# A change to a kernel

A Trainium2 kernel in raw Bass. Each change is traced through the code before it is run; then its result is given, and at the end why.

## The inputs

From the reference program:

~~~python
D_MODEL = 1024
BATCH = 1
SEQ = 512
DEPTH = 2
DEC_BATCH = 1
DEC_SEQ = 64
PAST_LEN = 1024
CHUNK = 64
MIX = D_MODEL
A_HEADS = 8
A_KV_HEADS = 2
A_HEAD_DIM = (MIX // 2) // A_HEADS
WINDOW = 128
WINDOW_CHUNKS = WINDOW // CHUNK
ROPE_THETA = 500000.0
ROPE_DIM = A_HEAD_DIM // 4
M_HEADS = 4
M_HEAD_DIM = (MIX // 2) // M_HEADS
D_FF = 4 * D_MODEL
NORM_EPS = 1e-6
NEG = -1e30
A_Q = A_HEADS * A_HEAD_DIM
A_KV = A_KV_HEADS * A_HEAD_DIM
M_W = M_HEADS * M_HEAD_DIM
IN_COLS = A_Q + 2 * A_KV + 4 * M_W + 2 * M_HEADS
kernel_name = 'hymba_mlstm_swa_sink_streaming_step'
_drawn_inputs = setup_inputs
def setup_inputs(seed: int = 0) -> dict:
    key = jax.random.key(seed)
    ks = jax.random.split(key, 20)
    f32 = jnp.float32
    nrm = lambda k, s: jax.random.normal(k, s, dtype=f32)
    gate_b = jnp.concatenate([
        0.1 * nrm(ks[9], (DEPTH, M_HEADS)),
        jnp.linspace(3.0, 6.0, M_HEADS, dtype=f32)[None, :] + 0.1 * nrm(ks[10], (DEPTH, M_HEADS))], axis=-1)
    return {
        'x_prompt': nrm(ks[0], (BATCH, SEQ, D_MODEL)),
        'x_sample': nrm(ks[1], (DEC_BATCH, DEC_SEQ, D_MODEL)),
        'cache_k': nrm(ks[2], (DEPTH, DEC_BATCH, WINDOW, A_KV_HEADS, A_HEAD_DIM)),
        'cache_v': nrm(ks[3], (DEPTH, DEC_BATCH, WINDOW, A_KV_HEADS, A_HEAD_DIM)),
        'state_C': 0.1 * nrm(ks[4], (DEPTH, DEC_BATCH, M_HEADS, M_HEAD_DIM, M_HEAD_DIM)),
        'state_n': 0.1 * nrm(ks[5], (DEPTH, DEC_BATCH, M_HEADS, M_HEAD_DIM)),
        'state_m': 0.5 * nrm(ks[6], (DEPTH, DEC_BATCH, M_HEADS)),
        'norm1_g': 1.0 + 0.02 * nrm(ks[7], (DEPTH, D_MODEL)),
        'w_in': nrm(ks[8], (DEPTH, D_MODEL, IN_COLS)) * D_MODEL ** -0.5,
        'gate_b': gate_b,
        'attn_sink': 0.5 * nrm(ks[11], (DEPTH, A_HEADS)),
        'mnorm_g': 1.0 + 0.02 * nrm(ks[12], (DEPTH, M_W)),
        'w_out': nrm(ks[13], (DEPTH, MIX, D_MODEL)) * MIX ** -0.5,
        'norm2_g': 1.0 + 0.02 * nrm(ks[14], (DEPTH, D_MODEL)),
        'w_up': nrm(ks[15], (DEPTH, D_MODEL, D_FF)) * D_MODEL ** -0.5,
        'w_down': nrm(ks[16], (DEPTH, D_FF, D_MODEL)) * D_FF ** -0.5,
        'final_g': 1.0 + 0.02 * nrm(ks[17], (D_MODEL,)),
    }
def setup_inputs(seed=0):
    import zlib
    import numpy as np
    out = dict(_drawn_inputs(seed))
    spreads = {}
    factors = {'attn_sink': 8.0, 'mnorm_g': 5.29, 'final_g': 8.245, 'norm2_g': 2.972}
    for name, (base, spread) in spreads.items():
        noise = np.random.default_rng([zlib.crc32(name.encode()), seed]).standard_normal(out[name].shape)
        drawn = base * np.exp(spread * noise) if base else spread * noise
        out[name] = __import__('jax').numpy.asarray(drawn.astype(out[name].dtype))
    for name, factor in factors.items():
        out[name] = (out[name] * factor).astype(out[name].dtype)
    return out
~~~

## The kernel

This version passes the check below. Parts that the changes do not touch are left out, as marked.

~~~python
from contextlib import ExitStack
import concourse.bass as bass
from concourse import mybir
F32 = mybir.dt.float32
F32R = mybir.dt.float32r
ALU = mybir.AluOpType
ACT = mybir.ActivationFunctionType
AX = mybir.AxisListType
P = 128
DM = 1024
KT = DM // P
SEQ, DEC = 512, 64
T = SEQ + DEC
HALF = T // 2
DEPTH = 2
L = 64
NC = T // L
SAMPLE = NC - 1
NP = (NC + 1) // 2
WIN = 128
AH, AG, AD = 8, 2, 64
AJ = AH // AG
MH, MD = 4, 128
AQ, AKV, MW = AH * AD, AG * AD, MH * MD
COL_K, COL_V = AQ, AQ + AKV
COL_MQ = AQ + 2 * AKV
COL_MK, COL_MV, COL_MO = COL_MQ + MW, COL_MQ + 2 * MW, COL_MQ + 3 * MW
# ... lines 28 to 31 left out
EPS = 1e-6
# ... lines 33 to 35 left out
E_TOP, E_LOW = 1e30, 1e-36
# ... lines 37 to 46 left out
UP = GROUPS * KT // 2
C_ID, C_ONE, C_COS, C_SIN = 0, 128, 256, 832
# ... lines 49 to 54 stand in the diff
    c[:, C_ID:C_ID + P] = np.eye(P)
    c[:, C_ONE:C_ONE + P] = 1.0
# ... lines 57 to 82 left out
def hymba_step(nc, inputs, outs):
# ... lines 84 to 86 left out
    with ExitStack() as ctx:
        def sem(name):
            return ctx.enter_context(nc.semaphore(name))
        base = (nc.sbuf_base + 63) // 64 * 64
        top = [base]
        def place(name, shape, dt=F32, where=None):
            size = 4
            for n in shape[1:]:
                size *= n
            off = top[0] if where is None else where
            if where is None:
                top[0] += (size + 31) // 32 * 32
                assert top[0] <= nc.sbuf_usable_end, (name, top[0] - nc.sbuf_usable_end)
            return nc.alloc_sbuf_tensor_at(name, shape, dt, offset=off)
# ... lines 101 to 108 left out
        xl_off = hh_off - KT * T * 4
# ... lines 110 to 124 left out
        tmp = [place(f"tmp{i}", [P, T]) for i in range(3)]
# ... lines 126 to 130 left out
        mix = place("mix", [P, 2, T], where=tmp_off)
        t2f = mix[:, :, :].rearrange("p a (b t) -> p (a b) t", b=2)
# ... lines 133 to 139 stand in the diff
        gains = place("gains", [P, 56])
# ... lines 141 to 147 stand in the diff
        vwin = place("vwin", [P, NC, P])
# ... lines 149 to 152 left out
        prob = place("prob", [P, AJ, 2 * P], where=tmp_off)
        pT2 = place("pT2", [P, AJ * P], where=tmp_off + AJ * 2 * P * 4)
# ... lines 155 to 169 stand in the diff
        s34 = place("s34", [P, 4, 2 * P], where=arena + 2 * 4 * P * 4)
        xn = [place("xn_a", [P, 4, T], where=hh_off), place("xn_b", [P, 4, T], where=hl_off)]
        def row(i, q=0):
            return z[32 * q:32 * q + MH, 8 + i, :]
# ... lines 174 to 176 left out
        bi_c = [small[0:MH, 24 + l:25 + l] for l in range(DEPTH)]
# ... lines 178 to 183 stand in the diff
        psum = ctx.enter_context(nc.psum_tensor("psum", [P, 8, 512], F32))
# ... lines 185 to 218 left out
        s_gt, s_gtd = sem("s_gt"), sem("s_gtd")
# ... lines 220 to 233 stand in the diff
        s_xg, s_yt, s_yed, s_yea = sem("s_xg"), sem("s_yt"), sem("s_yed"), sem("s_yea")
# ... lines 235 to 262 left out
        def gate_pieces(c, i):
            done = []
# ... lines 265 to 284 left out
        def rows(p):
            return L if p == NP - 1 else P
        def pair_cols(p):
            return slice(p * P, p * P + rows(p))
        def old_state(p):
            return 2 if p == NP - 1 else (p - 1) % 2
# ... lines 291 to 303 left out
        def _(sp):
# ... lines 305 to 315 left out
            for l in range(DEPTH):
                for p in range(S_MLP // 2 + 1):
# ... lines 318 to 322 left out
                    dst = stage[:, n % 2, :]
# ... lines 324 to 329 left out
                    elif p in (2, 3):
                        d5 = dst.rearrange("p (k q g c) -> p k q g c", k=KT, q=2, g=AG)
                        for q in range(2):
                            for g in range(AG):
                                col = g * AJ * AD + (2 * (p - 2) + q) * AD
                                sp.dma_start(d5[:, :, q, g, :], w_in[l, :, col:col + AD].rearrange(
                                    "(k p) c -> p k c", p=P)).then_inc(s_ld[n % 2], 16)
                    elif p < 12:
                        col = COL_K if p == 1 else (COL_MK, COL_MQ, COL_MO, COL_MV)[(p - 4) // 2] + (p % 2) * 2 * P
# ... lines 339 to 376 left out
        def _(pool):
            chain = [0]
            def link(ins):
                chain[0] += 1
                ins.then_inc(s_pool, 1)
                pool.wait_ge(s_pool, chain[0])
            def squares(n):
# ... lines 384 to 386 left out
                for k in range(tiles):
# ... lines 388 to 390 left out
                    else:
                        link(nc.gpsimd.tensor_tensor(sqr[:], x[:, k, :], x[:, k, :], ALU.mult))
                        last = nc.gpsimd.tensor_tensor(ssum[:], ssum[:], sqr[:], ALU.add)
# ... lines 394 to 408 stand in the diff
            chain = [0]
            def link(ins):
                chain[0] += 1
                ins.then_inc(s_act, 1)
                act.wait_ge(s_act, chain[0])
            A = nc.scalar.activation
            zf = z[:, :, :].rearrange("p a t -> p (a t)")
            def split(g):
# ... lines 417 to 423 left out
                if s == 0:
                    act.wait_ge(s_gz, 2)
                    A(w_hi[:, g % 2, :].rearrange("p (k a b) -> p k a b", k=KT, b=32)[:, :, 0:2, 0:MH],
                      gate_raw(n), ACT.Copy).then_inc(s_hi, 1)
                    return
                k = KT if s < S_WOA or s >= S_MLP else 4
                A(w_hi[:, g % 2, :].rearrange("p (k c) -> p k c", k=k),
                  stage[:, n % 2, :].rearrange("p (k q c) -> p k q c", k=k, q=2)[:, :, (s + 1) % 2, :],
                  ACT.Copy).then_inc(s_hi, 1)
# ... lines 433 to 484 left out
            for l in range(DEPTH):
# ... lines 486 to 513 left out
                A(vwin[:, 4:8, :], psum[:, 6, :].rearrange("p (n c) -> p n c", n=4), ACT.Copy).then_inc(s_seta, 1)
# ... lines 515 to 520 left out
                def fill(kind, c, i):
                    for s in slots_done(kind, c, i):
                        split(g0 + s + 2)
                        if S_MO <= s < S_MV:
                            act.wait_ge(s_evac, TILES * l + s + 1)
                            A(z[:, 12 + s - S_MO, :], z[:, 12 + s - S_MO, :], ACT.Exp, scale=-1.0).then_inc(s_moe, 1)
                fill("s", 0, 0)
                for c in range(NC):
# ... lines 529 to 532 left out
                    for j in range(AJ):
                        A(prob[:, j, 0:nk], psum[:, 4 + j // 2, (j % 2) * (WIN + L):(j % 2) * (WIN + L) + nk], ACT.Exp,
                          bias=att_s[:, 4 + j:5 + j], scale=A_SCALE, accum_out=att_s[:, 8 + j:9 + j])
                    act.wait_ge(s_sn, a + 1)
# ... lines 537 to 544 stand in the diff
                        act.wait_ge(s_g4, l + 1)
                        with nc.allow_non_contiguous_dma(reason="four values"):
                            act.dma_start(p_m[l].rearrange("b h -> h b"), g9[0:MH, NP - 2:NP - 1]).then_inc(s_kvo, 16)
                            act.dma_start(s_m[l].rearrange("b h -> h b"), g9[0:MH, NP - 1:NP]).then_inc(s_kvo, 16)
                    fill("a", c, 0)
                    act.wait_ge(s_T, a + 1)
                    if nk > L:
                        A(pT1[:], psum[:, 6, :], ACT.Copy).then_inc(s_pt1, 1)
                    fill("a", c, 1)
                    act.wait_ge(s_pv, a + 1)
                    A(hid_h[:, 0:AJ, c * L:(c + 1) * L], psum[:, 6, 0:AJ * L].rearrange("p (j q) -> p j q", j=AJ),
                      ACT.Copy).then_inc(s_aoh, 1)
                    fill("a", c, 2)
                ch = lambda b, p: psum[:, b, 0:MH * rows(p)].rearrange("p (h t) -> p h t", h=MH)
                tt = lambda buf, p: buf[:, 0:MH * rows(p)].rearrange("p (h t) -> p h t", h=MH)
                def scores_exp(p):
                    r = rows(p)
                    act.wait_ge(s_e, NP * l + p + 1)
                    A(eexp[0:r, :, 0:r], ch(5, p)[0:r], ACT.Exp).then_inc(s_ex, 1)
# ... lines 564 to 570 stand in the diff
                act.wait_ge(s_kvo, 16 * 6 * (l + 1))
                scores_exp(0)
                token_major(0, ktok, s_tk, s_kev)
                fill("a", NC, 0)
                fill("p", 0, 0)
# ... lines 576 to 600 stand in the diff
                fill("m", NP, 0)
                act.wait_ge(s_co, 2 * (l + 1))
                for w, (co, no) in enumerate(((p_C, p_n), (s_C, s_n))):
                    act.dma_start(co[l, 0].rearrange("h v k -> v h k"),
                                  cout[:, w, :].rearrange("p (h k) -> p h k", h=MH)).then_inc(s_cno, 16)
# ... lines 606 to 608 left out
                def up_hi_raw(g, pi):
                    act.wait_ge(*up_loaded(l, g, pi))
                    A(w_tile(w_hi, slot_m), raw_of(pi)[:, :, 0:P], ACT.Copy).then_inc(s_uh, 1)
                def up_hi_s21(u, n=3):
                    act.wait_ge(s_su, 4 * u + n)
                    A(w_tile(w_hi, slot_m + 1), s21[:].rearrange("p a k c -> p (a k) c"), ACT.Copy).then_inc(s_uh, 1)
                def up_hi_s34(u):
                    act.wait_ge(s_su, 4 * u + 4)
                    A(xh[:, 0:4, HALF:HALF + 2 * P], s34[:], ACT.Copy).then_inc(s_uh, 1)
                def up_hi_a22(pi):
                    A(w6_h[:], raw_of(pi)[:, 4:8, P:2 * P], ACT.Copy).then_inc(s_uh, 1)
                def down_hi(g, i):
                    act.wait_ge(*down_loaded(l, g, i))
                    A(w_tile(w_hi, slot_m + i), tile_raw(i), ACT.Copy).then_inc(s_hi, 1)
                def even_tile(u, pi):
# ... lines 624 to 626 left out
                    A(mix[:, 0, :], mix[:, 0, :], ACT.Square).then_inc(s_ev, 1)
                    act.wait_ge(s_ev, 2 * u + 2)
                    A(hid_h[:, 2 * pi, :], mix[:, 0, :], ACT.Copy).then_inc(s_hidh, 1)
# ... lines 630 to 767 left out
            def last_factor(half):
                lo, hi = ((0, 2), (2, 5))[half]
                part = lambda at: att_s[:, at + lo:at + hi]
# ... lines 771 to 776 left out
            def last_columns(t, n, bank):
                m = P if t < 4 else DEC
                act.wait_ge(s_yt, n)
                A(zf[0:m, t * DM + 512:(t + 1) * DM], psum[0:m, bank, :], ACT.Copy,
                  scale=att_s[0:m, t:t + 1]).then_inc(s_yea, 1)
# ... lines 782 to 800 left out
        def _(dve):
            chain = [0]
            def link(ins):
                chain[0] += 1
                ins.then_inc(s_dve, 1)
                dve.wait_ge(s_dve, chain[0])
            V = nc.vector
            f = lambda ap: ap.bitcast(F32)
            def split(g):
# ... lines 810 to 821 left out
                V.tensor_tensor(pick(w_lo), src, f(pick(w_hi)), ALU.subtract).then_inc(s_lo, 1)
            def norm_tile(n, k):
                dve.wait_ge(s_xh, KT * n + k + 1)
                V.scalar_tensor_tensor(xl[:, k, :], x[:, k, :], gain(n, k), f(xh[:, k, :]),
                                       ALU.mult, ALU.subtract).then_inc(s_xl, 1)
# ... lines 827 to 835 left out
            V.memset(eps_col, EPS).then_inc(s_gain, 1)
            V.memset(small[:, 1:2], 0.0).then_inc(s_fa, 2)
            V.memset(small[:, 2:3], 0.0).then_inc(s_fd, 2)
            V.memset(small[:, 3:4], 0.0).then_inc(s_fc, 2)
# ... lines 840 to 846 stand in the diff
            def copy_x(k):
# ... lines 848 to 894 left out
            for l in range(DEPTH):
# ... lines 896 to 911 left out
                def gates_scaled():
# ... lines 913 to 916 left out
                    else:
                        dve.wait_ge(s_tile, t0 + 1)
                        V.tensor_tensor(two(row(0)), a0[0:MH], two(rms[0:MH, :]), ALU.mult)
                        V.tensor_tensor(two(row(1, 1)), a0[32:32 + MH], two(rms[32:32 + MH, :]), ALU.mult).then_inc(s_evac, 1)
# ... lines 921 to 930 left out
                else:
# ... lines 932 to 937 stand in the diff
                for j in range(AJ):
                    rotary(l, S_AQ + j, qT[:, j, :])
                    split(g0 + S_AQ + j + 2)
                by_pair = lambda r: (r[:, 0:SEQ].rearrange("p (c t) -> p c t", c=NP - 1),
                                     r[:, SEQ:T].rearrange("p (c t) -> p c t", c=1))
                last_of = lambda v: v[:, :, v.shape[2] - 1:v.shape[2]]
                col = lambda i: tuple(g9[0:MH, 16 * i + a:16 * i + b].rearrange("p (c o) -> p c o", o=1)
# ... lines 945 to 959 left out
                def gates_exponents():
                    if l:
                        dve.wait_ge(s_kvo, 16 * 6 * l)
                    for m, big, b in zip(col(0), by_pair(row(6)), by_pair(row(2))):
                        ins = V.tensor_tensor(m, last_of(big), last_of(b), ALU.add)
                    link(ins)
# ... lines 966 to 973 stand in the diff
                    ins.then_inc(s_g2, 1)
                def gates_score_rows():
                    V.tensor_scalar(ncr[0:MH, :], row(6), -1.0, None, ALU.mult)
                    link(V.tensor_copy(acl[0:MH, 0:T], row(3)))
                    V.scalar_tensor_tensor(ncr[32:32 + MH, :], row(6), -1.0, f(ncr[0:MH, :]), ALU.mult, ALU.subtract)
# ... lines 979 to 989 stand in the diff
                                    ALU.mult).then_inc(s_g4, 1)
# ... lines 991 to 993 left out
                V.tensor_copy(cst[:, 2, :, 0:MD], psum[:, 5, :].rearrange("p (h v) -> p h v", h=MH))
# ... lines 995 to 1010 left out
                def fill(kind, c, i, early=True, late=True):
                    for s, m, whole in tiles_done(kind, c, i):
                        if not early:
                            pass
                        elif s < S_WOA:
                            tile = s - S_MK + (4 if S_MO <= s < S_MV else -4 if s >= S_MV else 0)
                            plain(s, z[:, tile, :], K_SCALE if s < S_MQ else None)
                        else:
                            add_x(t0 + tile_of(s) + m, 2 * (s - S_WOA) + m)
                        if whole and late:
                            split(g0 + s + 2)
                fill("s", 0, 0)
                for c in range(NC):
# ... lines 1024 to 1030 left out
                    V.scalar_tensor_tensor(att_s[:, 4:8], att_s[:, 0:4], -A_SCALE, nsink_c[l], ALU.mult, ALU.min).then_inc(s_neg, 1)
                    dve.wait_ge(s_neg, a + 1)
                    V.tensor_tensor(att_s[:, 12:16], att_s[:, 4:8], sink_c[l], ALU.add).then_inc(s_sn, 1)
# ... lines 1034 to 1049 left out
                    cs = slice(c * L, (c + 1) * L)
                    V.tensor_tensor(hid_l[:, 0:AJ, cs], psum[:, 6, 0:AJ * L].rearrange("p (j q) -> p j q", j=AJ),
# ... lines 1052 to 1060 stand in the diff
                tt = lambda buf, p: buf[:, 0:MH * rows(p)].rearrange("p (h t) -> p h t", h=MH)
                def weighted(p):
# ... lines 1063 to 1104 stand in the diff
                                    ALU.subtract).then_inc(s_hmd, 1)
                weighted(0)
                gate_of(NC, 0)
                fill("a", NC, 0)
                fill("p", 0, 0)
# ... lines 1110 to 1147 stand in the diff
                def up_lo_raw(u, pi, n=1):
                    dve.wait_ge(s_uh, 4 * u + n)
                    V.tensor_tensor(w_tile(w_lo, slot_m), raw_of(pi)[:, :, 0:P], f(w_tile(w_hi, slot_m)),
                                    ALU.subtract).then_inc(s_uw, 1)
                def up_lo_s21(u, n=2):
                    dve.wait_ge(s_uh, 4 * u + n)
                    V.tensor_tensor(w_tile(w_lo, slot_m + 1), s21[:].rearrange("p a k c -> p (a k) c"),
                                    f(w_tile(w_hi, slot_m + 1)), ALU.subtract).then_inc(s_uw, 1)
                def up_lo_s34(u, n=3):
                    dve.wait_ge(s_uh, 4 * u + n)
                    V.tensor_tensor(xl[:, 0:4, HALF:HALF + 2 * P], s34[:], f(xh[:, 0:4, HALF:HALF + 2 * P]),
                                    ALU.subtract).then_inc(s_uw, 1)
                def up_lo_a22(u, pi):
                    dve.wait_ge(s_uh, 4 * u + 4)
                    V.tensor_tensor(w6_l[:], raw_of(pi)[:, 4:8, P:2 * P], f(w6_h[:]), ALU.subtract).then_inc(s_uw, 1)
                def up_sums(g, pi, v, swapped=False):
# ... lines 1164 to 1171 left out
                    V.tensor_tensor(s1, a21, a22, ALU.add).then_inc(s_su, 1)
                    V.tensor_tensor(s3, a11, a21, ALU.add).then_inc(s_su, 1)
# ... lines 1174 to 1345 left out
            def last_factor(half):
                lo, hi = ((0, 2), (2, 5))[half]
                part = lambda at: att_s[:, at + lo:at + hi]
# ... lines 1349 to 1368 left out
        def _(pe):
            M = nc.tensor.matmul
            TR = nc.tensor.transpose
# ... lines 1372 to 1427 left out
            def fill(l, kind, c, i):
                for u in range(*fills[kind, c, i]):
                    unit(l, u)
# ... lines 1431 to 1457 left out
            for l in range(DEPTH):
# ... lines 1459 to 1487 left out
                for c in range(NC):
# ... lines 1489 to 1510 left out
                    old = nk // P * P
# ... lines 1512 to 1525 left out
                    if nk != WIN:
                        pe.wait_ge(s_pt2, n_pt2(l, c) + 1)
                        for g in range(AG):
                            ins = M(o4[g * AD:(g + 1) * AD], vwin[:, c, g * AD:(g + 1) * AD], of_group(pT2, g), start=not old, stop=True)
# ... lines 1530 to 1539 stand in the diff
                wide = lambda at, p: rconst[:, at:at + MH * P].rearrange("p (h t) -> p h t", h=MH)[:, :, 0:rows(p)]
                def scores(p):
# ... lines 1542 to 1563 stand in the diff
                token_major(0, 0, s_tk)
                fill(l, "a", NC, 0)
                fill(l, "p", 0, 0)
                pe.wait_ge(s_kev, NP * l + 1)
                pe.wait_ge(s_evac, TILES * l + S_WOA)
                token_major(0, 8, s_tv)
# ... lines 1570 to 1629 stand in the diff
                tile_m, slot_m, hid0 = TILES * l + S_MLP + 8, SLOTS * l + S_MLP, 8 * GROUPS * l
# ... lines 1631 to 1793 left out
    ins = [nc.dram_tensor(name, a.shape, F32, kind="ExternalInput").ap() for name, a in arrays.items()]
# ... lines 1795 to 1798 left out
~~~

## The check

Each version is built for the chip and then run in the instruction-level simulator with its race detector on. The run must end, and the outputs must be finite and agree with the reference within bounds. A version can fail by a data race, a semaphore race, a deadlock, NaN or inf, wrong values, a read of memory that it has not written, or a refusal by the build. The simulator fills memory that was never written with NaN and refuses most reads of bytes that still belong to an earlier tile. The race detector takes semaphore waits and drains, with what follows from them, as order. Queue order serves between TensorE's matmuls and transposes, except in the row-tile case below; on another engine it does not order a compute instruction's write after an earlier compute instruction's read, whatever the distance. It also counts as data races, when nothing orders them, two engines on one PSUM bank and 32-partition quadrant, reads included; two matmuls from different row tiles of one tiling mode into one bank and quadrant; and two Pool instructions in which different Q7 cores both read or both write the same 16 partitions, the cores being counted from each operand's start partition. A wait on an engine's compute instruction covers its earlier compute instructions. Most reads of SBUF or PSUM bytes last written under another tensor's name are refused, padding included.

## Change 1, to the kernel above

~~~diff
--- before.py
+++ after.py
@@ -49,6 +49,7 @@
 C_R = 1408
 R_SEL, R_ROW, R_NEG, R_ID = 0, 1024, 1536, 2048
 R_COLS = 2176
+R_BLOCK = 64 + 4
 def constants():
     import numpy as np
     c = np.zeros((P, C_R + R_COLS), np.float32)
@@ -133,7 +134,6 @@
         io = place("io", [P, 2 * P])
         ident, ones = io[:, 0:P], io[:, P:2 * P]
         rconst = place("rconst", [P, R_COLS], F32R)
-        bcr = place("bcr", [P, T], F32R)
         ncr = place("ncr", [P, T], F32R)
         acl = place("acl", [P, T + L], F32R)
         last_sq = place("last_sq", [P, T], where=xl_off)
@@ -141,7 +141,8 @@
         snap = place("snap", [P, 4, HALF], where=top[0])
         cst = place("cst", [P, 3, MH, MD + 1])
         g9 = place("g9", [P, 6 * 16])
-        gT = place("gT", [P, 2, NP * MH])
+        gT = place("gT", [P, NP, 3, MH])
+        gD = place("gD", [P, NP * MH])
         small = place("small", [P, 64])
         kout = place("kout", [P, 2, P])
         arena = top[0]
@@ -155,15 +156,12 @@
         end = top[0]
         top[0] = arena
         ktok = place("ktok", [P, MH, MD])
-        vtok = place("vtok", [P, MH, MD])
+        vtok = place("vtok", [P, MH, MD + 1])
         wsv = place("wsv", [P, MH, MD + 1])
         eexp = place("eexp", [P, MH, P])
         sw = place("sw", [P, MH, P], where=kT_off)
-        qw = place("qw", [P, MH, P], where=xl_off + 0 * MH * P * 4)
-        nq = place("nq", [P, MH, P], where=xl_off + 1 * MH * P * 4)
-        dsq = place("dsq", [P, MH, P], where=xl_off + 2 * MH * P * 4)
-        hsq = place("hsq", [P, MH, P], where=xl_off + 3 * MH * P * 4)
-        rstd = place("rstd", [P, MH, P], where=xl_off + 4 * MH * P * 4)
+        hx = place("hx", [P, MH, MD + 1], where=xl_off)
+        hs = place("hs", [P, MH, MD], where=xl_off + T * 4)
         top[0] = max(top[0], end)
         cout = place("cout", [P, 2, MH * MD], where=arena)
         s21 = place("s21", [P, 2, 4, P], where=arena)
@@ -178,6 +176,8 @@
         ms_c = [small[0:MH, 26 + l:27 + l] for l in range(DEPTH)]
         bf_c = [small[32:32 + MH, 24 + l:25 + l] for l in range(DEPTH)]
         att_s = small[:, 32:64]
+        h_sum, h_m2, h_rs, h_sq, h_den = (att_s[:, MH * i:MH * (i + 1)] for i in range(5))
+        three = lambda bank, r: psum[0:r, bank, 0:3 * (MD + 1)].rearrange("p (h d) -> p h d", h=3)
         def gain(n, k):
             r = 2 * DEPTH if n == 2 * DEPTH else n // 2 + (DEPTH if n % 2 else 0)
             return gains[:, r * KT + k:r * KT + k + 1]
@@ -220,14 +220,14 @@
         s_sc, s_neg, s_sn, s_p, s_pn = sem("s_sc"), sem("s_neg"), sem("s_sn"), sem("s_p"), sem("s_pn")
         s_T, s_pt1, s_pt2, s_pv = sem("s_T"), sem("s_pt1"), sem("s_pt2"), sem("s_pv")
         s_aoh, s_ao = sem("s_aoh"), sem("s_ao")
-        s_dn = sem("s_dn")
         s_tv, s_vev, s_tk, s_kev, s_wv = sem("s_tv"), sem("s_vev"), sem("s_tk"), sem("s_kev"), sem("s_wv")
-        s_e, s_ex, s_swp, s_sw, s_nd = sem("s_e"), sem("s_ex"), sem("s_swp"), sem("s_sw"), sem("s_nd")
-        s_bc, s_qw, s_nq, s_nm = sem("s_bc"), sem("s_qw"), sem("s_nq"), sem("s_nm")
-        s_dsq, s_hsq, s_em, s_mx = sem("s_dsq"), sem("s_hsq"), sem("s_em"), sem("s_mx")
-        s_nu, s_nn, s_u, s_st = sem("s_nu"), sem("s_nn"), sem("s_u"), sem("s_st")
-        s_ssm, s_s2, s_rs, s_hm, s_hmh, s_hmd = (sem("s_ssm"), sem("s_s2"), sem("s_rs"), sem("s_hm"), sem("s_hmh"),
-                                                 sem("s_hmd"))
+        s_e, s_ex, s_swp, s_sw = sem("s_e"), sem("s_ex"), sem("s_swp"), sem("s_sw")
+        s_ownc = sem("s_ownc")
+        s_own, s_old, s_hx, s_sqh = sem("s_own"), sem("s_old"), sem("s_hx"), sem("s_sqh")
+        s_hs, s_back = sem("s_hs"), sem("s_back")
+        s_u, s_st = sem("s_u"), sem("s_st")
+        s_s2, s_rs, s_hm, s_hmh, s_hmd = sem("s_s2"), sem("s_rs"), sem("s_hm"), sem("s_hmh"), sem("s_hmd")
+        s_zclear = sem("s_zclear")
         s_ct, s_co = sem("s_ct"), sem("s_co")
         s_lsq = sem("s_lsq")
         s_lhalf, s_lx, s_xgh = sem("s_lhalf"), sem("s_lx"), sem("s_xgh")
@@ -394,15 +394,15 @@
                         if k < tiles - 1:
                             link(last)
                 last.then_inc(s_sum, 1)
+            nc.gpsimd.memset(z[:, 13, :], 0.0).then_inc(s_zclear, 1)
             for l in range(DEPTH):
                 for p in range(NP):
                     pool.wait_ge(s_vev, NP * l + p + 1)
                     if p:
                         pool.wait_ge(s_u, NP * l + p)
                     r = rows(p)
-                    w = gT[0:r, 0, p * MH:(p + 1) * MH].rearrange("p (h o) -> p h o", o=1)
-                    nc.gpsimd.tensor_copy(wsv[0:r, :, MD:MD + 1], w)
-                    nc.gpsimd.tensor_tensor(wsv[0:r, :, 0:MD], vtok[0:r], w.to_broadcast([r, MH, MD]), ALU.mult).then_inc(s_wv, 1)
+                    w = gT[0:r, p, 0, :].rearrange("p (h o) -> p h o", o=1)
+                    nc.gpsimd.tensor_tensor(wsv[0:r], vtok[0:r], w.to_broadcast([r, MH, MD + 1]), ALU.mult).then_inc(s_wv, 1)
                 squares(2 * l + 2)
         @block.scalar
         def _(act):
@@ -537,8 +537,8 @@
                     A(att_s[:, 16:16 + AJ], att_s[:, 12:12 + AJ], ACT.Exp).then_inc(s_p, 1)
                     if c == 3:
                         act.wait_ge(s_g2, l + 1)
-                        A(row(7), row(7), ACT.Exp)
-                        A(row(1, 2), row(1, 2), ACT.Exp, scale=-2.0)
+                        A(row(5, 1), row(5, 1), ACT.Exp)
+                        A(row(5, 2), row(5, 2), ACT.Exp, scale=-2.0)
                         A(row(5), row(5), ACT.Exp)
                         A(g9[0:MH, 32:32 + NP], g9[0:MH, 32:32 + NP], ACT.Exp).then_inc(s_g3, 1)
                     if c == 4:
@@ -564,7 +564,24 @@
                 def token_major(p, dst, arrived, done):
                     r = rows(p)
                     act.wait_ge(arrived, NP * l + p + 1)
-                    A(dst[0:r], psum[0:r, 7, :].rearrange("p (h d) -> p h d", h=MH), ACT.Copy).then_inc(done, 1)
+                    A(dst[0:r, :, 0:MD], psum[0:r, 7, :].rearrange("p (h d) -> p h d", h=MH), ACT.Copy).then_inc(done, 1)
+                def own_part(p):
+                    r = rows(p)
+                    act.wait_ge(s_own, NP * l + p + 1)
+                    A(hx[0:r, 3], psum[0:r, 5, 0:MD + 1], ACT.Copy)
+                    A(hx[0:r, 0:3], three(6, r), ACT.Copy).then_inc(s_ownc, 1)
+                def head_squares(p):
+                    r = rows(p)
+                    act.wait_ge(s_hx, NP * l + p + 1)
+                    for h in range(MH):
+                        ins = A(hs[0:r, h, :], hx[0:r, h, 0:MD], ACT.Square, accum_out=h_sum[0:r, h:h + 1])
+                    ins.then_inc(s_sqh, 1)
+                def head_factor(p):
+                    r = rows(p)
+                    act.wait_ge(s_s2, NP * l + p + 1)
+                    link(A(h_rs[0:r], h_m2[0:r], ACT.Ln))
+                    link(A(h_rs[0:r], h_rs[0:r], ACT.Exp, scale=-0.5))
+                    A(h_sq[0:r], h_rs[0:r], ACT.Square, scale=0.5 ** 0.5).then_inc(s_rs, 1)
                 def finish(p):
                     act.wait_ge(s_hm, NP * l + p + 1)
                     A(hid_h[:, MH:2 * MH, pair_cols(p)], tt(tmp[2], p), ACT.Copy).then_inc(s_hmh, 1)
@@ -576,25 +593,17 @@
                 token_major(0, vtok, s_tv, s_vev)
                 fill("p", 0, 1)
                 for p in range(NP):
-                    a, r = NP * l + p, rows(p)
                     if p:
+                        own_part(p)
                         finish(p - 1)
                     fill("m", p, 0)
-                    act.wait_ge(s_nm, a + 1)
-                    A(z[:, 4:8, pair_cols(p)], ch(6, p), ACT.Copy)
-                    A(hsq[:, :, 0:r], ch(6, p), ACT.Square).then_inc(s_hsq, 1)
-                    act.wait_ge(s_nd, a + 1)
-                    A(dsq[:, :, 0:r], ch(4, p), ACT.Square, scale=EPS ** 0.5).then_inc(s_dsq, 1)
+                    head_squares(p)
                     if p < NP - 1:
                         token_major(p + 1, vtok, s_tv, s_vev)
                     fill("m", p, 1)
+                    head_factor(p)
                     if p < NP - 1:
                         scores_exp(p + 1)
-                    act.wait_ge(s_s2, a + 1)
-                    link(A(rstd[:, :, 0:r], tt(tmp[0], p), ACT.Ln))
-                    link(A(rstd[:, :, 0:r], rstd[:, :, 0:r], ACT.Exp, scale=-0.5))
-                    A(tt(tmp[1], p), rstd[:, :, 0:r], ACT.Square, scale=0.5 ** 0.5).then_inc(s_rs, 1)
-                    if p < NP - 1:
                         token_major(p + 1, ktok, s_tk, s_kev)
                     fill("m", p, 2)
                 finish(NP - 1)
@@ -840,7 +849,7 @@
             V.memset(small[:, 4:5], 0.0).then_inc(s_c22, 1)
             V.memset(f(w_hi[:, 0, :]), 0.0).then_inc(s_gz, 1)
             V.memset(f(w_lo[:, 0, :]), 0.0).then_inc(s_gz, 1)
-            for b in (bcr, ncr, acl):
+            for b in (ncr, acl):
                 link(V.memset(f(b[:]), 0.0))
             dve.wait_ge(s_xT, 1)
             V.tensor_copy(x[:, :, SEQ:T], psum[:, 7, :].rearrange("p (k t) -> p k t", k=KT)).then_inc(s_xs, 1)
@@ -932,6 +941,7 @@
                     gates_scaled()
                 link(V.tensor_scalar(row(4, 1), row(1, 1), bf_c[l], 0.0, ALU.add, ALU.min))
                 V.tensor_scalar(row(0), row(0), bi_c[l], None, ALU.add)
+                dve.wait_ge(s_zclear, 1)
                 V.memset(row(5), 1.0).then_inc(s_gf, 1)
                 plain(S_AV, vT[:])
                 split(g0 + 4)
@@ -966,8 +976,8 @@
                     V.memset(g9[0:MH, 16:17], 0.0)
                     V.tensor_copy(g9[0:MH, 17:17 + NP - 2], g9[0:MH, 0:NP - 2])
                     link(V.tensor_copy(g9[0:MH, 16 + NP - 1:16 + NP], ms_c[l]))
-                    V.tensor_tensor(row(1, 2), row(2), row(6), ALU.add)
-                    for r7, r5, a, big, m, d in zip(by_pair(row(7)), by_pair(row(5)), by_pair(row(3)), by_pair(row(6)), col(1), col(2)):
+                    V.tensor_tensor(row(5, 2), row(2), row(6), ALU.add)
+                    for r7, r5, a, big, m, d in zip(by_pair(row(5, 1)), by_pair(row(5)), by_pair(row(3)), by_pair(row(6)), col(1), col(2)):
                         V.tensor_tensor(r7, m.to_broadcast(r7.shape), big, ALU.subtract)
                         V.tensor_tensor(r5, a, last_of(big).to_broadcast(r5.shape), ALU.subtract)
                         ins = V.tensor_tensor(d, m, last_of(big), ALU.subtract)
@@ -979,11 +989,8 @@
                     V.tensor_tensor(acl[32:32 + MH, 0:T], row(3), f(acl[0:MH, 0:T]), ALU.subtract)
                 def gates_parts():
                     dve.wait_ge(s_g3, l + 1)
-                    link(V.tensor_scalar(row(1, 2), row(1, 2), EPS, E_TOP, ALU.mult, ALU.min))
-                    link(V.tensor_scalar(bcr[64:64 + MH, :], row(1, 2), E_LOW, None, ALU.max))
-                    V.scalar_tensor_tensor(bcr[96:96 + MH, :], row(1, 2), E_LOW, f(bcr[64:64 + MH, :]), ALU.max, ALU.subtract)
-                    link(V.tensor_copy(bcr[0:MH, :], row(7)))
-                    V.tensor_tensor(bcr[32:32 + MH, :], row(7), f(bcr[0:MH, :]), ALU.subtract)
+                    link(V.tensor_scalar(row(5, 2), row(5, 2), EPS, E_TOP, ALU.mult, ALU.min))
+                    link(V.tensor_scalar(row(5, 2), row(5, 2), E_LOW, None, ALU.max))
                     V.tensor_tensor(g9[0:MH, 48:48 + MH * NP].rearrange("p (c h) -> p c h", c=NP),
                                     g9[0:MH, 32:32 + NP].rearrange("p (c o) -> p c o", o=1).to_broadcast([MH, NP, MH]),
                                     ident[0:MH, 0:MH].rearrange("p (o h) -> p o h", o=1).to_broadcast([MH, NP, MH]),
@@ -1052,9 +1059,12 @@
                                     f(hid_h[:, 0:AJ, cs]), ALU.subtract).then_inc(s_ao, 1)
                     if c == 4:
                         dve.wait_ge(s_gt, l + 1)
-                        V.tensor_copy(gT[:, 0, 0:(NP - 1) * MH], psum[:, 7, 0:(NP - 1) * MH])
-                        V.tensor_copy(gT[0:L, 0, (NP - 1) * MH:NP * MH], psum[0:L, 7, (NP - 1) * MH:NP * MH])
-                        V.tensor_copy(gT[:, 1, 0:NP * MH], psum[:, 7, 64:64 + NP * MH]).then_inc(s_gtd, 1)
+                        for q in range(3):
+                            V.tensor_copy(gT[:, 0:NP - 1, q, :], psum[:, 7, 0:(NP - 1) * R_BLOCK].rearrange(
+                                "p (n c) -> p n c", n=NP - 1)[:, :, 32 * q:32 * q + MH])
+                            V.tensor_copy(gT[0:L, NP - 1, q, :],
+                                          psum[0:L, 7, (NP - 1) * R_BLOCK + 32 * q:(NP - 1) * R_BLOCK + 32 * q + MH])
+                        V.tensor_copy(gD[:], psum[:, 7, 384:384 + NP * MH]).then_inc(s_gtd, 1)
                     fill("a", c, 2)
                     gate_of(c, 2)
                 ch = lambda b, p: psum[:, b, 0:MH * rows(p)].rearrange("p (h t) -> p h t", h=MH)
@@ -1063,42 +1073,55 @@
                     r = rows(p)
                     dve.wait_ge(s_swp, NP * l + p + 1)
                     dve.wait_ge(s_ex, NP * l + p + 1)
+                    if p == 0:
+                        V.memset(vtok[:, :, MD:MD + 1], 1.0)
                     V.tensor_tensor(sw[0:r, :, 0:r], ch(4, p)[0:r], eexp[0:r, :, 0:r], ALU.mult).then_inc(s_sw, 1)
-                def from_state(p):
-                    r = rows(p)
-                    dve.wait_ge(s_bc, (NP - 1) * l + p)
-                    V.tensor_tensor(qw[:, :, 0:r], z[:, 4:8, pair_cols(p)], ch(5, p), ALU.mult).then_inc(s_qw, 1)
-                    dve.wait_ge(s_qw, (NP - 1) * l + p)
-                    dve.wait_ge(s_st, NP * l + p)
-                    V.tensor_tensor(nq[:, :, 0:r], qw[:, :, 0:r], cst[:, old_state(p), :, MD:MD + 1].to_broadcast([P, MH, r]),
-                                    ALU.mult).then_inc(s_nq, 1)
-                def den_sum(p):
-                    r = rows(p)
-                    dve.wait_ge(s_nq, (NP - 1) * l + p)
-                    dve.wait_ge(s_sw, NP * l + p + 1)
-                    V.tensor_tensor(nq[0:r, :, 0:r], nq[0:r, :, 0:r], sw[0:r, :, 0:r], ALU.add).then_inc(s_dn, 1)
                 def new_state(p):
+                    dve.wait_ge(s_u, NP * l + p + 1)
                     if p:
-                        dve.wait_ge(s_nm, NP * l + p)
                         dve.wait_ge(s_st, NP * l + p)
-                    for h in (MH - 1, 0, 1, 2):
-                        if h == MH - 1:
-                            dve.wait_ge(s_nu, NP * l + p + 1)
-                            new = psum[:, 4, 0:MD + 1]
-                        else:
-                            if h == 0:
-                                dve.wait_ge(s_u, NP * l + p + 1)
-                            new = psum[:, 7, h * (MD + 1):(h + 1) * (MD + 1)]
+                    for h in range(MH):
+                        new = psum[:, 4, h * (MD + 1):(h + 1) * (MD + 1)] if h < 3 else psum[:, 5, 2 * (MD + 1):3 * (MD + 1)]
                         if p == 0:
                             ins = V.tensor_copy(cst[:, 0, h], new)
                         else:
                             ins = V.scalar_tensor_tensor(cst[:, p % 2, h], cst[:, old_state(p), h],
-                                                         gT[:, 1, p * MH + h:p * MH + h + 1], new, ALU.mult, ALU.add)
-                        if h == MH - 1:
-                            ins.then_inc(s_nn, 1)
-                            if p:
-                                den_sum(p)
+                                                         gD[:, p * MH + h:p * MH + h + 1], new, ALU.mult, ALU.add)
                     ins.then_inc(s_st, 1)
+                def heads(p):
+                    r = rows(p)
+                    if p == 0:
+                        dve.wait_ge(s_own, NP * l + 1)
+                        V.tensor_copy(hx[0:r, 0:3], three(6, r))
+                        V.tensor_copy(hx[0:r, 3], psum[0:r, 5, 0:MD + 1]).then_inc(s_hx, 1)
+                    else:
+                        dve.wait_ge(s_ownc, (NP - 1) * l + p)
+                        dve.wait_ge(s_old, (NP - 1) * l + p)
+                        for h in range(MH):
+                            old = (psum[0:r, 7, h * (MD + 1):(h + 1) * (MD + 1)] if h < 3
+                                   else psum[0:r, 5, MD + 1:2 * (MD + 1)])
+                            ins = V.scalar_tensor_tensor(hx[0:r, h], old, gT[0:r, p, 1, h:h + 1], hx[0:r, h], ALU.mult, ALU.add)
+                        ins.then_inc(s_hx, 1)
+                def head_sums(p):
+                    r = rows(p)
+                    dve.wait_ge(s_hx, NP * l + p + 1)
+                    den = hx[0:r, :, MD]
+                    link(V.scalar_tensor_tensor(h_den[0:r], den, EPS, den, ALU.mult, ALU.mult))
+                    link(V.tensor_tensor(h_den[0:r], h_den[0:r], gT[0:r, p, 2, :], ALU.max))
+                    dve.wait_ge(s_sqh, NP * l + p + 1)
+                    V.scalar_tensor_tensor(h_m2[0:r], h_sum[0:r], 1.0 / MD, h_den[0:r], ALU.mult, ALU.add).then_inc(s_s2, 1)
+                def scaled(p):
+                    r = rows(p)
+                    dve.wait_ge(s_rs, NP * l + p + 1)
+                    dve.wait_ge(s_s2, NP * l + p + 1)
+                    link(V.scalar_tensor_tensor(h_sq[0:r], h_sq[0:r], -1.0, h_m2[0:r], ALU.mult, ALU.mult))
+                    link(V.scalar_tensor_tensor(h_rs[0:r], h_sq[0:r], 1.5, h_rs[0:r], ALU.add, ALU.mult))
+                    V.tensor_tensor(hs[0:r], hx[0:r, :, 0:MD],
+                                    h_rs[0:r].rearrange("p (h o) -> p h o", o=1).to_broadcast([r, MH, MD]),
+                                    ALU.mult).then_inc(s_hs, 1)
+                def gated(p):
+                    dve.wait_ge(s_back, NP * l + p + 1)
+                    V.tensor_tensor(tt(tmp[2], p), ch(7, p), z[:, 12:16, pair_cols(p)], ALU.mult).then_inc(s_hm, 1)
                 def low_part(p):
                     dve.wait_ge(s_hmh, NP * l + p + 1)
                     V.tensor_tensor(hid_l[:, MH:2 * MH, pair_cols(p)], tt(tmp[2], p), f(hid_h[:, MH:2 * MH, pair_cols(p)]),
@@ -1110,38 +1133,28 @@
                 fill("p", 0, 1)
                 gate_of(NC, 1)
                 for p in range(NP):
-                    a, r = NP * l + p, rows(p)
-                    if p:
-                        from_state(p)
                     new_state(p)
                     if p:
-                        fill("m", p - 1, 2)
+                        gated(p - 1)
+                    fill("m", p, 0)
+                    heads(p)
+                    if p:
                         low_part(p - 1)
-                    fill("m", p, 0)
-                    dve.wait_ge(s_dsq, a + 1)
-                    dve.wait_ge(s_em, a + 1)
-                    V.tensor_tensor(dsq[:, :, 0:r], dsq[:, :, 0:r], ch(5, p), ALU.max).then_inc(s_mx, 1)
+                    head_sums(p)
                     fill("m", p, 1)
-                    dve.wait_ge(s_ssm, a + 1)
-                    dve.wait_ge(s_mx, a + 1)
-                    m2, r2, hm, rs = tt(tmp[0], p), tt(tmp[1], p), tt(tmp[2], p), rstd[:, :, 0:r]
-                    V.scalar_tensor_tensor(m2, ch(6, p), 1.0 / MD, dsq[:, :, 0:r], ALU.mult, ALU.add).then_inc(s_s2, 1)
+                    scaled(p)
                     if p < NP - 1:
                         weighted(p + 1)
-                    else:
-                        fill("m", NP, 0, late=False)
-                    dve.wait_ge(s_rs, a + 1)
-                    link(V.scalar_tensor_tensor(r2, r2, -1.0, m2, ALU.mult, ALU.mult))
-                    link(V.scalar_tensor_tensor(rs, r2, 1.5, rs, ALU.add, ALU.mult))
-                    link(V.tensor_tensor(rs, rs, z[:, 12:16, pair_cols(p)], ALU.mult))
-                    V.tensor_tensor(hm, z[:, 4:8, pair_cols(p)], rs, ALU.mult).then_inc(s_hm, 1)
+                        fill("m", p, 2)
                 fill("m", NP - 1, 2)
-                low_part(NP - 1)
+                fill("m", NP, 0, late=False)
                 for w in range(2):
                     dve.wait_ge(s_ct, 2 * (l + 1))
-                    V.tensor_copy(cout[:, w, :], psum[:, 6 + w, :])
+                    V.tensor_copy(cout[:, w, :], psum[:, 6 - w, :])
                     V.tensor_copy(kout[0:MH, w, :], psum[0:MH, 4, w * P:(w + 1) * P]).then_inc(s_co, 1)
                 fill("m", NP, 0, early=False)
+                gated(NP - 1)
+                low_part(NP - 1)
                 tile_m, slot_m = t0 + S_MLP + 8, g0 + S_MLP
                 hid0 = 8 * GROUPS * l
                 bank_d, bank_c = 2 * (tile_m % 2), 2 * ((tile_m + 1) % 2)
@@ -1530,10 +1543,12 @@
                     ins.then_inc(s_pv, 1)
                     if c == 4:
                         pe.wait_ge(s_g4, l + 1)
+                        pe.wait_ge(s_zclear, 1)
                         for p in range(NP):
                             r = L if p == NP - 1 else P
-                            TR(psum[0:r, 7, p * MH:(p + 1) * MH], row(5)[:, p * P:p * P + r], ident[0:MH, 0:MH])
-                        M(psum[:, 7, 64:64 + NP * MH], ones[0:MH, :], g9[0:MH, 48:48 + NP * MH], start=True, stop=True).then_inc(s_gt, 1)
+                            TR(psum[0:r, 7, p * R_BLOCK:(p + 1) * R_BLOCK], z[0:R_BLOCK, 13, p * P:p * P + r],
+                               ident[0:R_BLOCK, 0:R_BLOCK])
+                        M(psum[:, 7, 384:384 + NP * MH], ones[0:MH, :], g9[0:MH, 48:48 + NP * MH], start=True, stop=True).then_inc(s_gt, 1)
                     fill(l, "a", c, 2)
                 sel = lambda i: rconst[:, R_SEL + i * P:R_SEL + (i + 1) * P]
                 head = lambda p, h: slice(h * rows(p), (h + 1) * rows(p))
@@ -1542,22 +1557,51 @@
                     r, cs = rows(p), pair_cols(p)
                     e5 = psum[:, 5, 0:MH * r].rearrange("p (h t) -> p h t", h=MH)
                     if p:
-                        pe.wait_ge(s_mx, NP * l + p)
+                        pe.wait_ge(s_st, NP * l + p)
+                    for h in range(MH):
+                        ins = M(psum[0:r, 4, head(p, h)], z[:, h, cs], z[:, 4 + h, cs], start=True, stop=True)
+                    ins.then_inc(s_swp, 1)
+                    if p:
+                        pe.wait_ge(s_hx, NP * l + p)
                     M(e5, rconst[:, R_ID:R_ID + P], wide(R_NEG, p), start=True, stop=False)
                     M(e5, acl[:, p * P:(p + 1) * P], wide(R_ROW, p), start=False, stop=False)
                     for h in range(MH):
                         ins = M(psum[:, 5, head(p, h)], sel(h), ncr[:, cs], start=False, stop=h == MH - 1)
                     ins.then_inc(s_e, 1)
-                    if p:
-                        pe.wait_ge(s_dsq, NP * l + p)
-                    for h in range(MH):
-                        ins = M(psum[0:r, 4, head(p, h)], z[:, h, cs], z[:, 4 + h, cs], start=True, stop=True)
-                    ins.then_inc(s_swp, 1)
                 def token_major(p, tile, signal):
                     r = rows(p)
                     for h in range(MH):
                         ins = TR(psum[0:r, 7, h * MD:(h + 1) * MD], z[:, tile + h, pair_cols(p)], ident)
                     ins.then_inc(signal, 1)
+                part = lambda r, bank, n: psum[0:r, bank, n * (MD + 1):(n + 1) * (MD + 1)]
+                def own_keys(p):
+                    a, r = NP * l + p, rows(p)
+                    pe.wait_ge(s_sw, a + 1)
+                    pe.wait_ge(s_vev, a + 1)
+                    for h in range(MH):
+                        ins = M(part(r, 6, h) if h < 3 else part(r, 5, 0), sw[0:r, h, 0:r], vtok[0:r, h], start=True, stop=True)
+                    ins.then_inc(s_own, 1)
+                def state_parts(p):
+                    a, r = NP * l + p, rows(p)
+                    pe.wait_ge(s_kev, a + 1)
+                    pe.wait_ge(s_wv, a + 1)
+                    for h in range(MH):
+                        ins = M(part(P, 4, h) if h < 3 else part(P, 5, 2), ktok[0:r, h], wsv[0:r, h], start=True, stop=True)
+                    ins.then_inc(s_u, 1)
+                def from_state(p):
+                    a, r = NP * l + p, rows(p)
+                    pe.wait_ge(s_hm, a)
+                    pe.wait_ge(s_st, a)
+                    for h in range(MH):
+                        ins = M(part(r, 7, h) if h < 3 else part(r, 5, 1), z[:, 4 + h, pair_cols(p)], cst[:, old_state(p), h],
+                                start=True, stop=True)
+                    ins.then_inc(s_old, 1)
+                def back(p):
+                    r = rows(p)
+                    pe.wait_ge(s_hs, NP * l + p + 1)
+                    for h in range(MH):
+                        ins = TR(psum[:, 7, head(p, h)], hs[0:r, h], ident[0:r, 0:r])
+                    ins.then_inc(s_back, 1)
                 pe.wait_ge(s_evac, TILES * l + S_MO)
                 pe.wait_ge(s_rcon, 1)
                 scores(0)
@@ -1570,60 +1614,30 @@
                 fill(l, "p", 0, 1)
                 pe.wait_ge(s_ao, NC * (l + 1))
                 for p in range(NP):
-                    a, r, cs = NP * l + p, rows(p), pair_cols(p)
-                    pe.wait_ge(s_ex, a + 1)
+                    a = NP * l + p
+                    own_keys(p)
+                    state_parts(p)
                     if p:
-                        for h in range(MH):
-                            ins = M(psum[:, 5, head(p, h)], sel(h), bcr[:, cs], start=True, stop=True)
-                        ins.then_inc(s_bc, 1)
-                    pe.wait_ge(s_sw, a + 1)
-                    pe.wait_ge(s_vev, a + 1)
-                    if p:
-                        pe.wait_ge(s_s2, a)
-                    for h in range(MH):
-                        ins = M(psum[:, 6, head(p, h)], vtok[0:r, h], sw[0:r, h, 0:r], start=h == 0, stop=p == 0 and h == MH - 1)
-                    if p == 0:
-                        ins.then_inc(s_nm, 1)
-                    pe.wait_ge(s_kev, a + 1)
-                    pe.wait_ge(s_wv, a + 1)
-                    M(psum[:, 4, 0:MD + 1], ktok[0:r, MH - 1], wsv[0:r, MH - 1], start=True, stop=True).then_inc(s_nu, 1)
-                    for h in range(MH - 1):
-                        ins = M(psum[:, 7, h * (MD + 1):(h + 1) * (MD + 1)], ktok[0:r, h], wsv[0:r, h], start=True, stop=True)
-                    ins.then_inc(s_u, 1)
+                        back(p - 1)
                     fill(l, "m", p, 0)
                     if p:
-                        pe.wait_ge(s_qw, (NP - 1) * l + p)
-                        pe.wait_ge(s_st, a)
-                        for h in range(MH):
-                            ins = M(psum[:, 6, head(p, h)], cst[:, old_state(p), h, 0:MD], qw[:, h, 0:r], start=False, stop=h == MH - 1)
-                        ins.then_inc(s_nm, 1)
-                    for h in range(MH):
-                        ins = M(psum[:, 5, head(p, h)], sel(MH + h), bcr[:, cs], start=True, stop=True)
-                    ins.then_inc(s_em, 1)
-                    if p:
-                        pe.wait_ge(s_dn, (NP - 1) * l + p)
-                    pe.wait_ge(s_nn, a + 1)
-                    den = nq[:, :, 0:r] if p else sw[0:r, :, 0:r]
-                    M(psum[:, 4, 0:MH * r].rearrange("p (h t) -> p h t", h=MH), ones[0:den.shape[0], :], den,
-                      start=True, stop=True).then_inc(s_nd, 1)
+                        from_state(p)
+                    fill(l, "m", p, 1)
                     if p < NP - 1:
-                        pe.wait_ge(s_st, a + 1)
+                        pe.wait_ge(s_hx, a + 1)
                         token_major(p + 1, 8, s_tv)
-                    fill(l, "m", p, 1)
-                    pe.wait_ge(s_hsq, a + 1)
-                    M(psum[:, 6, 0:MH * r].rearrange("p (h t) -> p h t", h=MH), ones, hsq[:, :, 0:r], start=True, stop=True).then_inc(s_ssm, 1)
-                    if p < NP - 1:
                         scores(p + 1)
                         pe.wait_ge(s_vev, a + 2)
                         token_major(p + 1, 0, s_tk)
                     fill(l, "m", p, 2)
                 fill(l, "m", NP, 0)
                 pe.wait_ge(s_st, NP * (l + 1))
-                pe.wait_ge(s_s2, NP * (l + 1))
+                pe.wait_ge(s_hx, NP * (l + 1))
                 for w in range(2):
                     for h in range(MH):
-                        TR(psum[:, 6 + w, h * P:(h + 1) * P], cst[:, 1 - w, h, 0:MD], ident)
+                        TR(psum[:, 6 - w, h * P:(h + 1) * P], cst[:, 1 - w, h, 0:MD], ident)
                     TR(psum[0:MH, 4, w * P:(w + 1) * P], cst[:, 1 - w, :, MD], ident).then_inc(s_ct, 1)
+                back(NP - 1)
                 wom_first(l)
                 for u in range(8 * S_WOM + 8, 8 * S_MLP):
                     unit(l, u)
~~~

### Trace

**Step 1. The diff, hunk by hunk.**
- `R_BLOCK = 68`; `bcr` is removed.
- `gT` becomes `[P, NP, 3, MH]`; `gD` is new; `vtok` gains a 129th column; `hx` and `hs` lie at `xl_off`.
- `h_sum` to `h_den` alias `att_s` columns 0 to 19; `three` views a bank as three blocks of 129.
- Semaphores: the `s_nm`/`s_nd`/`s_bc` family goes; `s_ownc`, `s_own`, `s_old`, `s_hx`, `s_sqh`, `s_hs`, `s_back`, `s_zclear` come.
- Pool clears `z[:, 13, :]` and multiplies all of `vtok`, column 128 included.
- ACT: gate exponentials move to `row(5, 1)` and `row(5, 2)`; `own_part`, `head_squares`, `head_factor` are new.
- DVE: gate parts stay in z tile 13; `gT`/`gD` copies; `heads`, `head_sums`, `scaled`, `gated`; a new tail order.
- PE: 68-row transposes into bank 7; `own_keys`, `state_parts`, `from_state`, `back`; new scores order; final transposes go to banks 6 and 5.

**Step 2. Gate transposes.** Five blocks of 68 end at column 340; the `gD` product takes 384 to 403, inside 512. `row(5, q)` is partitions 32q to 32q+3 of z tile 13, so the block columns are 32q to 32q+3, as the copies read. In layer 0, who wrote partitions 4 to 31 and 36 to 63? The Pool memset, and PE has `pe.wait_ge(s_zclear, 1)`. DVE waits for it before `V.memset(row(5), 1.0)`. In layer 1 those partitions hold data left by layer 0. Whether an omitted start-up line stages something else in z cannot be seen. The block for p = 4 writes only 64 partitions, and the copy reads `psum[0:L, ...]`.

**Step 3. Space and overlays.** `bcr` frees 2304 bytes, while `gT` and `gD` add 160 and `vtok` 32, so the total falls. `hx` takes 2064 bytes at `xl_off`; `hs` starts at 2304 and ends at 4352, inside the 18432 of `xl`. Could PE still read `xl` for the input projection? PE waits `s_evac` for `S_WOA` before `token_major(0, 8, s_tv)`, and `s_own` follows that, so the first `hx` write is later.

**Step 4. The ones column.** DVE writes `vtok[:, :, MD:MD + 1]` in `weighted(0)`, after waits on `s_swp` and `s_ex`. `own_keys` waits `s_sw`, whose instruction follows the memset on DVE. Pool reads the column at p = 0 after `s_vev` alone. The chain is `s_vev`, `s_tv`, PE's wait on `s_evac` at `S_WOA`. It reaches DVE after the memset only if the last projection tile is evacuated in `fill("a", NC, 0)` or `fill("p", 0, 0)`. The fill table is left out, so this place stays open.

**Step 5. Arithmetic.** `sw` is key by query, so `sw.T @ vtok` gives 128 numerators and the denominator per query. The old-state product is scaled by `gT[..., 1, :]`, the former row 7. `h_m2` is the sum of squares over 128 plus max(EPS·den², clipped row). The Newton step is rs·(1.5 − 0.5·m2·rs²). `back` returns to channel order, and `gated` applies the gate. The values agree with the removed form.

**Step 6. First trip, p = 0.** PE: `own_keys(0)` writes bank 6 columns 0 to 386 and bank 5 columns 0 to 128, `s_own` = 1. `state_parts(0)` writes bank 4 columns 0 to 386 and bank 5 columns 258 to 386, `s_u` = 1. Does anyone read bank 5 meanwhile? DVE's `heads(0)` does, but `new_state(0)` stands before it with `dve.wait_ge(s_u, NP * l + p + 1)`, so PE has finished. ACT has no `own_part` at p = 0. ACT's earlier read in `scores_exp(0)` is covered: `weighted(0)` waits `s_ex`, and PE waits `s_sw`. This trip is ordered.

**Step 7. Middle trip, p = 1, layer 0.** The readers change. ACT runs
`act.wait_ge(s_own, NP * l + p + 1)`
`A(hx[0:r, 3], psum[0:r, 5, 0:MD + 1], ACT.Copy)`.
It may start once `s_own` = 2. PE, directly after the increment of `s_own`, enters `state_parts(1)` with `pe.wait_ge(s_kev, a + 1)` and `pe.wait_ge(s_wv, a + 1)`, and its fourth matmul writes `part(P, 5, 2)`, bank 5 columns 258 to 386 on all partitions.

Does either wait lie behind ACT's copy? `s_kev` = 2 is raised by `token_major(1, ktok, ...)` in ACT's p = 0 trip, before `own_part(1)`. `s_wv` = 2 comes from Pool, which waits `s_vev` = 2 (also ACT's p = 0 trip) and `s_u` = 1. Neither needs `own_part(1)`. In the other direction ACT waits on no `s_u`. `s_ownc` is waited for only by DVE in `heads`. So the ACT read and the PE write of bank 5 have no order.

**Step 8. Do disjoint columns excuse it?** The Trainium skill's PSUM page says collisions go by bank and 32-partition quadrant, not address, and that a TensorE write beside a ScalarE read of disjoint columns raises the error. Both accesses cover quadrants 0 to 3 of bank 5, so they conflict.

**Step 9. Second pair in the same trip.** DVE's `new_state(1)` waits `s_u` = 2 and, for h = 3, reads bank 5 columns 258 to 386. ACT's `own_part(1)` read of bank 5 is unordered with that too, since `s_ownc` is waited for only later in `heads(1)`. Two readers count as well.

**Step 10. Remaining places.** `from_state(1)` writes banks 7 and 5 after `s_hm`, raised by `gated(0)`, which follows `new_state(1)` on DVE, so DVE's reads are ordered; ACT's bank 5 read is still not tied in by the printed lines. `back(0)` overwrites bank 7 after the `s_kev` wait in `state_parts(1)`. `own_part(1)` overwrites `hx` after `s_own`, hence after `s_sw` and `scaled(0)`. `scores(p + 1)` writes bank 5 after `s_hx`, which follows `s_ownc`. Last trip, p = 4: `own_part(4)` reads partitions 0 to 63 of bank 5 while `state_parts(4)` writes all 128, the same fault on two quadrants.

**Step 11. Deadlock.** At p = 0, `s_u`, `s_hx`, `s_sqh`, `s_s2`, `s_rs`, `s_hs` come in that order; PE needs only `s_hx` before the next token transposes and `s_st` and `s_hx` before the scores. At p = 1, `s_sw`, `s_own`, `s_u`, `s_back`, `s_hm`, `s_old`, `s_hx` form a chain without a cycle in the printed lines.

**Step 12. Weighing.** Certain on every schedule, from pair 1 of layer 0: bank 5 is read by ACT in `own_part(1)` with nothing ordering it against PE's head-3 write in `state_parts(1)`, nor against DVE's read in `new_state(1)`. Only possible: Pool's read of the ones column, which hangs on the unseen fill table. Values, space and operands look sound. The forecast is a data race in the form of a PSUM bank conflict.

Verdict before the run: it fails with a data race (chance of passing: 5 in 100).

### Result

The version failed with a data race.

~~~text
PsumBankConflict: PSUM bank conflict (core 0): Activation READ(psum) and the earlier PE WRITE(psum) both use PSUM bank 5, partitions 0-31, and nothing orders them: the earlier instruction is PE instruction #1459 and engine Activation is only synchronized with PE instructions through #1455.
Prior Instruction I-7330 :  PE Matmult out=[dt.float32@psum_set+2818:[[4096, 128], [1, 129]]] in=[dt.float32@wsv_96_set+387:[[516, 128], [1, 129]], dt.float32@ktok_94_set+384:[[512, 128], [1, 128]]] start_tensor_calc=True stop_tensor_calc=True tile_size=(128, 128) tile_position=(0, 0)  update:S[s_u]++1
Current Instruction I-801 : ACT Activation wait:S[s_own]>=2 out=[dt.float32@hx_99_set+387:[[516, 128], [1, 129]]] in=[dt.float32@psum_set+2560:[[4096, 128], [1, 129]], 0, 1, 0] func=ActivationFunctionType.Copy 
~~~

## Trying a fix

Step 7 found this: `s_own` at 2, ACT reading bank 5 from 2560, PE #1459 writing 2818, order known only through #1455. PE needs `s_ownc` before `state_parts`, which also orders step 9's read. Separately, DVE's late fill before `gated(NP - 1)` likely deadlocks with ACT's `finish(NP - 1)`.

~~~diff
--- before.py
+++ after.py
@@ -1153,7 +1153,7 @@
                     V.tensor_copy(cout[:, w, :], psum[:, 6 - w, :])
                     V.tensor_copy(kout[0:MH, w, :], psum[0:MH, 4, w * P:(w + 1) * P]).then_inc(s_co, 1)
-                fill("m", NP, 0, early=False)
                 gated(NP - 1)
                 low_part(NP - 1)
+                fill("m", NP, 0, early=False)
                 tile_m, slot_m = t0 + S_MLP + 8, g0 + S_MLP
                 hid0 = 8 * GROUPS * l
@@ -1584,4 +1584,6 @@
                 def state_parts(p):
                     a, r = NP * l + p, rows(p)
+                    if p:
+                        pe.wait_ge(s_ownc, (NP - 1) * l + p)
                     pe.wait_ge(s_kev, a + 1)
                     pe.wait_ge(s_wv, a + 1)
~~~

`own_part` raises `s_ownc` four times a layer, so the count fits, and it needs only `s_own`: no cycle. Both bank 5 pairs close. With the late fill last, ACT's `finish(NP - 1)` gets `s_hm` before DVE needs the splits that ACT makes afterwards. The open risk is layer 1, whose transposes read z tile 13 left by layer 0, and left-out waits on the banks after the last trip. A pass is more likely than not. Chance of passing: 77 in 100.

The patched version passed the check.

The run confirms the `s_ownc` wait; the patched version was not run on a chip. The wait cures the fault, but also holds back heads 0 to 2, which write bank 4: a wait before head 3 alone would keep that overlap. The first hunk guesses at the left-out waits of `split`. No run tested it alone, so a deadlock is not shown, and it takes back the change's place for the late fill.

## Why change 1 failed

The deciding rule is the checker's, one bank and 32-partition quadrant; the Trainium skill's PSUM page states it too. Before the change the state products went to banks 4 and 7 and ACT's copy read bank 6, whose next PE write waited for `s_hsq`. By that page, a TensorE write beside a ScalarE read raises `PSUM_COLLISION` and can return wrong data, so a chip would be harmed whenever the two overlap (not run).

The trace in hindsight. The forecast was right, and steps 7 and 8 decided it. Step 3 miscounts: `place` rounds each size up to 32 bytes, so `gT` and `gD` add 192 bytes, not 160; the total still falls.

In the patched version `s_ownc` orders step 9's second pair through `s_u`, and it ties in step 10's ACT read, since `from_state` follows `state_parts` on PE. Step 4 rested on the unseen fill table and step 2's open point on left-out lines; the passing run reported no fault at either place. Step 11 followed only p = 0 and p = 1. The tail, where ACT's `finish(NP - 1)` stands before `fill("m", NP, 0)` while DVE's late fill stands before `gated(NP - 1)`, was not traced for a cycle. Whether one exists rests on the left-out waits in `split`, and the run of the patched version, which moved the late fill, does not settle it.

To carry over. When a change packs products with separate completion signals into one PSUM bank and 32-partition quadrant, check that each reader of an early product also waits for, or holds back, the matmul that later writes other columns of that bank. Then check readers on two different engines against each other.
